# A change to a kernel

A Trainium2 kernel in raw Bass. Each change is traced through the code before it is run; then its result is given, and at the end why.

## The inputs

From the reference program:

~~~python
D_MODEL = 1024
BATCH = 1
SEQ = 1024
DEPTH = 1
N_HEADS = 8
HEAD_DIM = 64
N_KV_HEADS = 2
GROUP = N_HEADS // N_KV_HEADS
ATTN_WIDTH = N_HEADS * HEAD_DIM
KV_WIDTH = 2 * N_KV_HEADS * HEAD_DIM
N_NSA_BRANCHES = 3
CMP_BLOCK = 32
CMP_STRIDE = 16
CMP_HIDDEN = 64
SEL_BLOCK = 64
SEL_TOP_N = 16
WINDOW = 512
Q_BLOCK = 128
POOL_GROUPS = 4
POOL_GROUP_DIM = 128
POOL_WIDTH = POOL_GROUPS * POOL_GROUP_DIM
POOL_WINDOWS = (2, 4, 8, 16)
N_MIXERS = 2
D_FF = 4 * D_MODEL
IN_WIDTH = ATTN_WIDTH + N_NSA_BRANCHES * KV_WIDTH + N_NSA_BRANCHES * N_HEADS + POOL_WIDTH + N_MIXERS * D_MODEL
EPS = 1e-6
NEG = -1e30
FORCE = 1e6
kernel_name = "nsa_pool_gated_hybrid"
_drawn_inputs = setup_inputs
def setup_inputs(seed: int = 0) -> dict:
    key = jax.random.key(seed)
    ks = jax.random.split(key, 16)
    def nrm(k, shape, fan_in):
        return jax.random.normal(k, shape, jnp.float32) * (fan_in ** -0.5)
    def gain(k, shape):
        return 1.0 + 0.02 * jax.random.normal(k, shape, jnp.float32)
    return {
        "x": jax.random.normal(ks[0], (BATCH, SEQ, D_MODEL), jnp.float32),
        "norm1_g": gain(ks[1], (DEPTH, D_MODEL)),
        "w_in": nrm(ks[2], (DEPTH, D_MODEL, IN_WIDTH), D_MODEL),
        "cmp_pe": 0.02 * jax.random.normal(ks[3], (DEPTH, 2, CMP_BLOCK, HEAD_DIM), jnp.float32),
        "cmp_w1": nrm(ks[4], (DEPTH, 2, CMP_BLOCK, HEAD_DIM, CMP_HIDDEN), CMP_BLOCK * HEAD_DIM),
        "cmp_w2": nrm(ks[5], (DEPTH, 2, CMP_HIDDEN, HEAD_DIM), CMP_HIDDEN),
        "w_attn_proj": nrm(ks[6], (DEPTH, ATTN_WIDTH, D_MODEL), ATTN_WIDTH),
        "w_pool": nrm(ks[7], (DEPTH, POOL_GROUPS, POOL_GROUP_DIM, POOL_GROUP_DIM), POOL_GROUP_DIM),
        "pool_scale": gain(ks[8], (DEPTH, POOL_WIDTH)),
        "w_pool_proj": nrm(ks[9], (DEPTH, POOL_WIDTH, D_MODEL), POOL_WIDTH),
        "w_out": nrm(ks[10], (DEPTH, D_MODEL, D_MODEL), D_MODEL),
        "norm2_g": gain(ks[11], (DEPTH, D_MODEL)),
        "w_ff1": nrm(ks[12], (DEPTH, D_MODEL, D_FF), D_MODEL),
        "w_ff2": nrm(ks[13], (DEPTH, D_FF, D_MODEL), D_FF),
        "final_g": gain(ks[14], (D_MODEL,)),
    }
def setup_inputs(seed=0):
    import zlib
    import numpy as np
    out = dict(_drawn_inputs(seed))
    spreads = {}
    factors = {'norm1_g': 4.742,
     'cmp_pe': 200.0,
     'pool_scale': 18.338,
     'norm2_g': 13.312,
     'final_g': 23.653}
    for name, (base, spread) in spreads.items():
        noise = np.random.default_rng([zlib.crc32(name.encode()), seed]).standard_normal(out[name].shape)
        drawn = base * np.exp(spread * noise) if base else spread * noise
        out[name] = __import__('jax').numpy.asarray(drawn.astype(out[name].dtype))
    for name, factor in factors.items():
        out[name] = (out[name] * factor).astype(out[name].dtype)
    return out
~~~

## The kernel

This version passes the check below. Parts that the changes do not touch are left out, as marked.

~~~python
import concourse.bass as bass
from concourse import mybir
from contextlib import ExitStack
def hybrid_trunk(nc, x, norm1_g, w_in, cmp_pe, cmp_w1, cmp_w2, w_attn_proj, w_pool, pool_scale,
                 w_pool_proj, w_out, norm2_g, w_ff1, w_ff2, final_g, out):
    f32 = mybir.dt.float32
    f32r = mybir.dt.float32r
    ALU = mybir.AluOpType
    ACT = mybir.ActivationFunctionType
    P = 128
    S, D = x.shape[1], x.shape[2]
    KT = D // P
    TT = S // P
    HALF = 512
    FF = w_ff1.shape[2]
    HEADS, HD, GROUPS = 8, 64, 2
    GR = HEADS // GROUPS
# ... lines 18 to 29 left out
    U_POOL, U_GATE, U_KC, U_VC, U_KS, U_VS, U_KW, U_VW, U_Q = 0, 4, 5, 6, 7, 8, 9, 10, 11
# ... lines 31 to 35 left out
    HK = KT // 2
    PAIRS = FF // (2 * P)
    RP = 2
    ROUNDS = PAIRS // RP
    I_B11, I_B21, I_T2, I_T1, I_T3, I_B22, I_T4, N_PROD = 0, 1, 2, 3, 4, 5, 6, 7
    QUADS = KT // 4
# ... lines 42 to 46 left out
    HALVES = 2 * KT
# ... lines 48 to 57 left out
    with ctx:
        def sem(name):
            return ctx.enter_context(nc.semaphore(name))
# ... lines 61 to 73 left out
        ident = place("ident", [P, P])
        ones = place("ones", [P, P])
        gcol = place("gcol", [P, GAINS])
        g2, psc, gf = gcol[:, 0:KT], gcol[:, KT:KT + 4], gcol[:, KT + 4:]
        qscale = place("qscale", [P, N1])
        ssum = place("ssum", [P, TT])
        msq = place("msq", [P, TT])
# ... lines 81 to 175 left out
        TAIL = cursor[0]
# ... lines 177 to 187 left out
        TILE = HALF * 4
# ... lines 189 to 210 left out
        sums = [[at(f"csum{b}_{e}", [P, HALF], left[b] if e == 0 else spare[b]) for e in range(2)] for b in range(4)]
# ... lines 212 to 232 left out
        ost = at("ost", [P, 4, D], TAIL)
        sqs = at("sqs", [P, 2, HALF], TAIL + 8 * TILE)
        sqf = at("sqf", [P, 2, HALF], TAIL + 10 * TILE)
        cursor[0] = ARENA + 32768
        xF = place("xF", [P, KT, S])
        psU = ctx.enter_context(nc.psum_tensor("psU", [P, 4, HALF], f32))
        psX = ctx.enter_context(nc.psum_tensor("psX", [P, 4, HALF], f32))
        psS0 = psU[:, 0:2, :].rearrange("p b n -> p (b n)")
        psS1 = psU[:, 2:4, :].rearrange("p b n -> p (b n)")
        proj = nc.dram_tensor("proj_scratch", [N1 * P, S], f32).ap()
# ... lines 243 to 249 left out
        u_done = sem("u_done")
# ... lines 251 to 279 left out
        res = [sem("res0"), sem("res1")]
        pre_ready, op_raw, op_hi, op_lo = sem("pre_ready"), sem("op_raw"), sem("op_hi"), sem("op_lo")
        up_in, dn_in = [sem(f"up_in{c}") for c in range(4)], [sem(f"dn_in{c}") for c in range(4)]
        t_ready, copied, summed = sem("t_ready"), sem("copied"), sem("summed")
        sq_ready = sem("sq_ready")
        sq_sum, ms_done, root2, inv_ready = sem("sq_sum"), sem("ms_done"), sem("root2"), sem("inv_ready")
        relued, squared, hid_hi, hid_lo, hid_sum = sem("relued"), sem("squared"), sem("hid_hi"), sem("hid_lo"), sem("hid_sum")
        st_res, ld_res = sem("st_res"), [sem(f"ld_res{c}") for c in range(4)]
        added = [[sem(f"added{b}_{e}") for e in range(2)] for b in range(4)]
# ... lines 289 to 294 stand in the diff
            return 16 * (n // 2 + 1) + 16 * len(twice)
        def proj_col(n):
            return O_POOL + P * n if n < U_GATE else O_GATE if n == U_GATE else O_GATE - 6 * P + P * (n - U_KC) if n < U_Q \
                else P * (n - U_Q)
        first_block = [0]
# ... lines 300 to 320 left out
        g1b = psU[:, 2:4]
# ... lines 322 to 325 left out
        def up_done(p, i):
            return 2 * N5 + DONE_ROUND * (p // RP) + N_PROD * (p % RP) + i + 1
# ... lines 328 to 340 left out
        def item_done(g):
            r, c = divmod(g, ITEMS)
            k, i = divmod(c, N_PROD)
            return up_done(RP * r + k, i) if k < RP else down_done(r, k - RP, i, 1)
# ... lines 345 to 352 left out
        HID_AT = {I_T2: 0, I_T3: 1, I_B22: 2, I_T4: 3}
        HID_NAME = ("A11", "A22", "A12", "S1")
        HID_LO = ("A11", "A22", "A12", "S2", "S1", "S3", "S4")
        def tokens(c):
            return slice(HALF, 2 * HALF) if c in (1, 3) else slice(0, HALF)
# ... lines 358 to 361 left out
        HI_ORDER = [(name, j) for j in range(HK) for name in ("A11", "S3")] + \
                   [(name, j) for j in range(HK) for name in ("A12", "A22", "S1", "S2", "S4")]
        LO_ORDER = [(name, j) for j in range(HK) for name in ("A11", "S3")] + \
                   [(name, j) for j in range(HK) for name in ("A12", "S2", "S1", "S4", "A22")]
        RAW_ORDER = [("S3", j) for j in range(HK)] + [(name, j) for j in range(HK) for name in ("S1", "S2", "S4")]
        PRODUCTS = (("A11", "X"), ("A12", "Z"), ("S2", "X"), ("S1", "Y"), ("S3", "X"), ("S4", "Y"), ("A22", "X"))
        def up_bank(p, which):
            q = p % RP
            return {"X": psU[:, 2 * (p // RP % 2) + q], "Y": psX[:, q], "Z": psX[:, 2 + q]}[which]
        def down_bank(r, d, which, e):
            return {"X": psU[:, 2 * ((r + 1 + d) % 2) + e], "Y": psX[:, e], "Z": psX[:, 2 + e]}[which]
        def down_place(d, c, e):
            m = 4 * d + 2 * (c in (1, 2)) + e
# ... lines 375 to 380 stand in the diff
        def turn_bank(t, q):
            return psX[:, 2 * (t % 2) + q]
        block = ctx.enter_context(nc.Block())
        @block.sync
        def _(sp):
            def load(n, src, slot):
                sp.wait_ge(w_hi, n - 1)
                sp.wait_ge(w_lo, n - 1)
                sp.dma_start(wraw[:, slot], src).then_inc(w_raw[slot], 16)
# ... lines 390 to 396 left out
            for lo, src in ((0, norm2_g[0]), (KT, pool_scale[0]), (KT + 4, final_g)):
                gain_rows = src.rearrange("(k p) -> k p", p=P)
# ... lines 399 to 405 left out
            def load_unit(n):
                if n < N1:
                    load(n, w_in_u[:, :, bass.ds(proj_col(n), P)], n % 2)
                elif n < N3:
# ... lines 410 to 423 left out
            def load_shifted(dst, unit, s):
                src = rows(unit).rearrange("(g d) t -> d g t", d=HD)
                sp.dma_start(dst[0:HD], src).then_inc(s, 16)
                sp.dma_start(dst[HD:P, :, 0:S - 1], src[:, :, 1:S]).then_inc(s, 16)
            def load_twice(dst, unit, s):
                src = rows(unit).rearrange("(g d) t -> d g t", d=HD)
                for side in range(2):
                    sp.dma_start(dst[side * HD:(side + 1) * HD], src).then_inc(s, 16)
            def load_q(it):
# ... lines 433 to 435 left out
                src = proj[U_Q * P + g * GR * HD:U_Q * P + (g + 1) * GR * HD, i * P:(i + 1) * P]
# ... lines 437 to 538 left out
            def store_res(m):
                for h in range(2):
                    cols = slice(h * HALF, (h + 1) * HALF)
                    sp.wait_ge(res[h], m + 1)
                    sp.dma_start(resid[m * P:(m + 1) * P, cols], xT[:, m, cols]).then_inc(st_res, 16)
# ... lines 544 to 546 left out
            def load_set(n, c):
                r, k = divmod(n, SETS)
                p, d = RP * r + k, k - RP
                half, side = divmod(c, 2)
                if k < RP:
                    src = w_ff1_u[:, HK * half:HK * (half + 1), (2 * p + side) * P:(2 * p + side + 1) * P]
                    dst = raw[c][:]
                else:
                    src = w_ff2_u[:, HK * r + half:HK * (r + 1):2, 4 * P * d + 2 * P * side:4 * P * d + 2 * P * (side + 1)]
                    dst = raw[c][:].rearrange("p (q e) n -> p q (e n)", q=RP)
                sp.dma_start(dst, src).then_inc(up_in[c], 16)
            def load_down(m, split):
                sp.wait_ge(w_lo, split)
                sp.dma_start(raw_dn[m % 4][:], w_ff2_u[:, HK * (ROUNDS - 1):HK * ROUNDS, m * P:(m + 1) * P]).then_inc(dn_in[m % 4], 16)
            N_SETS = SETS * (ROUNDS - 1) + RP
# ... lines 562 to 566 left out
            for n in range(1, N_SETS):
                past = N5 + N_PROD * (n - 1)
                sp.wait_ge(w_lo, past + I_T1 + 1)
                load_set(n, 0)
                sp.wait_ge(t_ready, 4 * n)
                load_set(n, 2)
                sp.wait_ge(w_lo, past + I_T3 + 1)
                load_set(n, 1)
                sp.wait_ge(w_lo, past + I_B22 + 1)
                load_set(n, 3)
# ... lines 577 to 584 stand in the diff
                    sp.wait_ge(added[b][e], 16 * QUADS * (ROUNDS - 1))
            for i in range(HALVES):
                m, cols = i % KT, slice(i // KT * HALF, (i // KT + 1) * HALF)
                if i >= 4:
                    sp.wait_ge(ld_res[i % 4], 16 * (i // 4))
                sp.dma_start(xF[:, m, cols], resid[m * P:(m + 1) * P, cols]).then_inc(ld_res[i % 4], 16)
            for t in range(TT // 2):
                store_out(t)
# ... lines 593 to 599 stand in the diff
            def link(ins):
                count[0] += 1
                ins.then_inc(chain_p, 1)
                pool.wait_ge(chain_p, count[0])
            link(pool.memset(ident[:], 0.0))
            link(pool.affine_select(out=ident[:], in_=ident[:], compare_op=ALU.not_equal, fill=1.0, base=0,
                                    pattern=[[-1, P]], channel_multiplier=1))
            pool.memset(epsb[:], EPS)
            pool.memset(ones[:], 1.0).then_inc(consts, 1)
# ... lines 609 to 648 left out
            for m in range(HK):
                for h in range(2):
                    s = 2 * m + h
                    pool.wait_ge(res[h], m + 1)
                    xs = xT[:, m, h * HALF:(h + 1) * HALF]
                    if m == 0:
                        pool.tensor_tensor(sqa[:, h * HALF:(h + 1) * HALF], xs, xs, ALU.mult).then_inc(sq_sum, 1)
# ... lines 656 to 661 left out
            pool.wait_ge(st_res, 16 * HALVES)
            for r in range(ROUNDS - 1):
                for d in range(QUADS):
                    for c in range(4):
                        for e in range(2):
                            rows, cols = down_place(d, c, e)
                            if c == 3:
                                pool.wait_ge(copied, copied_down(r, d, 3, e))
# ... lines 670 to 672 left out
                            pool.dma_start(resid[rows, cols], sums[b][e][:], accum_op=ALU.add).then_inc(added[b][e], 16)
        @block.scalar
        def _(act):
            def split_hi(n, slot, raw_count, first=False, used=None):
                act.wait_ge(w_raw[slot], raw_count)
                if not first:
                    act.wait_ge(u_done, 2 * (n - 1) if used is None else used)
                nc.scalar.activation(whi[:, slot], wraw[:, slot], ACT.Copy).then_inc(w_hi, 1)
# ... lines 681 to 687 left out
            def root(t):
                act.wait_ge(ss_ready, t + 1)
                nc.scalar.activation(msq[:, t:t + 1], ssum[:, t:t + 1], ACT.Sqrt, scale=1.0 / D, bias=epsb[:]).then_inc(rms_ready, 1)
# ... lines 691 to 774 left out
            def exponentials(it, r, k):
# ... lines 776 to 779 left out
                nc.scalar.activation(PB[it % 2][:, r, lo:hi], PB[it % 2][:, r, lo:hi], ACT.Exp,
                                     scale=2.0 ** -(g * GR + r + 1), bias=nb[:, it % 2, r, k:k + 1],
                                     accum_out=esum[:, it % 2, r, k:k + 1]).then_inc(exp_done, 1)
            def prob_hi(B, kind):
# ... lines 784 to 786 left out
                nc.scalar.activation(pth[:, B % 2], psX[:, B % 2], ACT.Copy).then_inc(pt_hi, 1)
            def out_half(it):
# ... lines 789 to 791 left out
                nc.scalar.activation(otmp[:], psX[HD:P, 2], ACT.Copy).then_inc(o_half, 1)
            def gate_hi(q, h):
                act.wait_ge(u_done, 2 * (NZ + q) + h + 1)
                if q:
                    act.wait_ge(st_z[h], 16 * q)
                nc.scalar.activation(zst[:, h], psX[:, 3], ACT.Tanh, scale=0.5).then_inc(z_ready, 1)
# ... lines 798 to 823 left out
            def part_hi(dst, src):
                nc.scalar.activation(dst, src, ACT.Copy).then_inc(yo_hi, 1)
# ... lines 826 to 835 left out
            def mixed(m, u):
                act.wait_ge(xr_t, m + 1)
                nc.scalar.activation(xT[:, 0:4, bass.ds(P * m, P)],
                                     psX[:, 2 * u].rearrange("p (k t) -> p k t", k=4), ACT.Copy).then_inc(xT_a, 1)
                for h in range(2):
                    act.wait_ge(c_sum, 2 * m + h + 1)
                    nc.scalar.activation(ahi[:, bass.ds(m, 1), h * HALF:(h + 1) * HALF], ct[:, h:h + 1], ACT.Copy,
                                         scale=0.5).then_inc(c_hi, 1)
# ... lines 844 to 848 left out
            def item_hi(g):
                n, i = divmod(g, N_PROD)
                if g < N_LAST:
                    if i in (I_B11, I_B21):
                        act.wait_ge(up_in[2 * i], 16 * (n + 1))
                    if i == I_B22:
                        act.wait_ge(up_in[3], 16 * (n + 1))
                    if i in (I_T1, I_T2, I_T3, I_T4):
                        act.wait_ge(t_ready, 4 * n + {I_T1: 1, I_T2: 2, I_T3: 3, I_T4: 4}[i])
# ... lines 858 to 860 left out
                if g < 2:
                    act.wait_ge(u_done, 2 * (N5 - 1))
                elif g < RING:
                    act.wait_ge(u_done, 2 * N5)
                elif g < N_LAST + RING:
                    act.wait_ge(u_done, item_done(g - RING))
                else:
                    act.wait_ge(u_done, up_done(PAIRS - 1, N_PROD - 1))
                nc.scalar.activation(weights_of(g)[0], raw_of(g), ACT.Copy).then_inc(w_hi, 1)
            def op_high(name, j):
                dst = ops[name, j, 0][:]
                if name in ("S1", "S2", "S4"):
                    act.wait_ge(op_raw, RAW_ORDER.index((name, j)) + 1)
                    nc.scalar.activation(dst, raws[name, j][:], ACT.Copy).then_inc(op_hi, 1)
                elif name == "S3":
                    act.wait_ge(op_raw, RAW_ORDER.index((name, j)) + 1)
                    nc.scalar.activation(dst, raws[name, j][:], ACT.Copy, scale=g2[:, j:j + 1]).then_inc(op_hi, 1)
                else:
                    m, h = {"A11": (j, 0), "A12": (j + HK, 0), "A22": (j + HK, 1)}[name]
                    act.wait_ge(res[h], m + 1)
# ... lines 881 to 886 stand in the diff
            for m in range(KT):
                n = N4 + m
                if m < KT - 1:
                    split_hi(n + 1, (n + 1) % 2, raw_need(n + 1))
                else:
# ... lines 892 to 894 left out
                if m < HK:
                    op_high("A11", j)
                    act.wait_ge(res[1], m + 1)
                    if j < HK - 1:
                        pre_product(j)
                    op_high("S3", j)
                else:
# ... lines 902 to 904 left out
                    square_x(m, 0)
                    op_high("A22", j)
                    if j == HK - 1:
                        item_hi(2)
                    for name in ("S1", "S2"):
# ... lines 910 to 925 stand in the diff
                if d:
                    act.wait_ge(added[b][e], 16 * (QUADS * r + d))
                else:
                    act.wait_ge(hid_sum, 4 * (RP * r + e + 1))
                    act.wait_ge(hid_lo, hid_counts(RP * r + e)[0] + 3)
                nc.scalar.activation(sums[b][e][:], down_bank(r, d, which, e), ACT.Copy).then_inc(copied, 1)
            def hidden_hi(p, c):
                t = sums[SUM_TILE[c]][p % RP][:]
                act.wait_ge(relued, 4 * p + c + 1)
                nc.scalar.activation(t, t, ACT.Square).then_inc(squared, 1)
                if c < 3 or p >= PAIRS - RP:
                    if p == 1 and c == 0:
                        act.wait_ge(st_res, 16 * HALVES)
                    act.wait_ge(squared, 4 * p + c + 1)
                    nc.scalar.activation(hid[HID_NAME[c], p % RP, 0][:], t, ACT.Copy).then_inc(hid_hi, 1)
            def hidden_sums_hi(p, names):
                for name in names:
                    act.wait_ge(hid_sum, 4 * p + ("S1", "S2", "S4", "S3").index(name) + 1)
                    nc.scalar.activation(hid[name, p % RP, 0][:], hid_raw[name, p % RP][:], ACT.Copy).then_inc(hid_hi, 1)
            def root2_of():
                for h in range(2):
                    act.wait_ge(ms_done, 2)
                    nc.scalar.activation(inv2[:, h * HALF:(h + 1) * HALF], psU[:, 2 + h], ACT.Sqrt, scale=1.0 / D, bias=epsb[:]).then_inc(root2, 1)
            for r in range(ROUNDS):
                for k in range(SETS if r < ROUNDS - 1 else RP):
                    p, d = RP * r + k, k - RP
# ... lines 952 to 975 stand in the diff
                cols = slice(h * HALF, (h + 1) * HALF)
                act.wait_ge(res[h], KT + m + 1)
                if m and (i - 2) % KT and i >= 2:
# ... lines 979 to 985 stand in the diff
            def result(t):
# ... lines 987 to 994 stand in the diff
                square_f(i)
                if i == KT + 1:
                    root_f(0)
                if i in (KT + 3, KT + 5):
# ... lines 999 to 1003 left out
        def _(dve):
# ... lines 1005 to 1016 left out
            def normalize(t):
                dve.wait_ge(rms_ready, t + 1)
                nc.vector.reciprocal(msq[:, t:t + 1], msq[:, t:t + 1]).then_inc(rstd_ready, 1)
                dve.wait_ge(rstd_ready, t + 1)
                xs = xt[:, t, :].rearrange("p (h n) -> p h n", h=2)
                nc.vector.scalar_tensor_tensor(out=xs, in0=xs, scalar=msq[:, t:t + 1], in1=g1b,
                                               op0=ALU.mult, op1=ALU.mult).then_inc(xs_ready, 1)
# ... lines 1024 to 1049 left out
            nc.vector.tensor_copy(gcol[:], psU[:, 3, 0:GAINS]).then_inc(gain_ready, 1)
            h_low(7)
            def evac_proj(n, slot, col, reuse=None):
                dve.wait_ge(u_done, 2 * n + 2 if n else 3)
                if reuse is not None:
                    dve.wait_ge(st_proj[slot], reuse)
                nc.vector.tensor_scalar(stage[:, slot, HALF:], psU[:, proj_bank(n, 1)], qscale[:, col], None, ALU.mult).then_inc(ev[1], 1)
# ... lines 1057 to 1072 left out
            def take_y(s):
                k, h = s // 2, s % 2
                ps = wait_misc()
                nc.vector.tensor_scalar(yraw[:, k, h * HALF:(h + 1) * HALF], ps, psc[:, k:k + 1], None,
                                        ALU.mult).then_inc(misc_ev, 1)
# ... lines 1078 to 1082 left out
            def key_lo(b, dst, src):
                dve.wait_ge(k_hi, b + 1)
                nc.vector.tensor_tensor(dst[HD:P], src[HD:P], dst[HD:P].bitcast(f32), ALU.subtract).then_inc(k_ready, 1)
# ... lines 1086 to 1174 left out
            def maxima(it, r):
# ... lines 1176 to 1189 left out
                nc.vector.tensor_tensor_reduce(out=row[:, r, a:b], in0=psS1[:, 0:b - a], in1=TW[:, (WIN_TILES + 1) * P - (b - a):],
                                               scale=1.0, scalar=-3e38, op0=ALU.add, op1=ALU.max, accum_out=mx[:, it % 2, r, 1:2])
# ... lines 1192 to 1252 left out
            for h in range(2):
                cols = slice(h * HALF, (h + 1) * HALF)
                part_lo(ylo[:, :, cols], yraw[:, :, cols], yhi[:, :, cols], h + 1)
            part_lo(olo[:, 0:2], oraw[0][:], ohi[:, 0:2], 3)
            for h in range(2):
                cols = slice(h * HALF, (h + 1) * HALF)
# ... lines 1259 to 1261 left out
            def mix(n, m, u):
# ... lines 1263 to 1275 left out
                for h in range(2):
                    cols = slice(h * HALF, (h + 1) * HALF)
# ... lines 1278 to 1309 left out
            def op_rawly(name, j):
# ... lines 1311 to 1315 left out
                if name == "S1":
                    dve.wait_ge(pre_ready, j + 1)
                    src, other, col, op1 = xT[:, m, HALF:], dst, m, ALU.add
                elif name == "S2":
                    dve.wait_ge(op_raw, RAW_ORDER.index(("S1", j)) + 1)
                    src, other, col, op1 = xT[:, j, 0:HALF], raws["S1", j][:], j, ALU.subtract
                else:
                    dve.wait_ge(op_raw, RAW_ORDER.index(("S2", j)) + 1)
                    src, other, col, op1 = xT[:, m, 0:HALF], raws["S2", j][:], m, ALU.add
                nc.vector.scalar_tensor_tensor(out=dst, in0=src, scalar=g2[:, col:col + 1], in1=other,
                                               op0=ALU.mult, op1=op1).then_inc(op_raw, 1)
            def op_low(name, j):
# ... lines 1328 to 1332 left out
                if name == "S3":
                    src, col = raws[name, j][:], j
                else:
                    col, h = {"A11": (j, 0), "A12": (j + HK, 0), "A22": (j + HK, 1)}[name]
                    src = xT[:, col, h * HALF:(h + 1) * HALF]
                nc.vector.scalar_tensor_tensor(out=lo, in0=src, scalar=g2[:, col:col + 1], in1=hi, op0=ALU.mult,
                                               op1=ALU.subtract).then_inc(op_lo, 1)
            def residual(m, h):
                n, cols = N4 + m, slice(h * HALF, (h + 1) * HALF)
# ... lines 1342 to 1384 left out
            def norm2_factor(h):
                cols = slice(h * HALF, (h + 1) * HALF)
                dve.wait_ge(root2, h + 1)
                nc.vector.reciprocal(inv2[:, cols], inv2[:, cols]).then_inc(inv_ready, 1)
            SUM_BANK = ("Z", "X", "Y", "X")
            def add_up(p, i):
                c = SUM_AT[i]
                t = sums[SUM_TILE[c]][p % RP][:]
                dve.wait_ge(copied, copied_up(p, (0, 2, 1)[c]))
                dve.wait_ge(u_done, up_done(p, i))
                nc.vector.tensor_tensor(t, up_bank(p, SUM_BANK[c]), t, ALU.add).then_inc(summed, 1)
            def relu(p, c):
                r, q = divmod(p, RP)
                t = sums[SUM_TILE[c]][q][:]
                if not p:
                    dve.wait_ge(inv_ready, 1 + c % 2)
                if c == 3:
                    dve.wait_ge(u_done, up_done(p, I_T4))
                    if r:
                        dve.wait_ge(added[3][q], 16 * QUADS * r)
                    src = up_bank(p, "X")
                else:
                    dve.wait_ge(summed, summed_up(p, c))
                    src = t
                nc.vector.scalar_tensor_tensor(out=t, in0=src, scalar=0.0, in1=inv2[:, tokens(c)], op0=ALU.max,
                                               op1=ALU.mult).then_inc(relued, 1)
            def hidden_lo(p, c):
                name = HID_NAME[c]
                done = hid_counts(p)[0] + c + 1
                dve.wait_ge(hid_hi, done)
                nc.vector.tensor_tensor(hid[name, p % RP, 1][:], sums[SUM_TILE[c]][p % RP][:],
                                        hid[name, p % RP, 0][:].bitcast(f32), ALU.subtract).then_inc(hid_lo, 1)
            def hidden_sums(p, names):
                q = p % RP
                a11, a12, a22, a21 = (sums[b][q][:] for b in range(4))
                s1, s2, s3, s4 = (hid_raw[name, q][:] for name in ("S1", "S2", "S3", "S4"))
                for name in names:
                    if name == "S1":
                        dve.wait_ge(squared, 4 * p + 4)
                        nc.vector.tensor_tensor(s1, a21, a22, ALU.add).then_inc(hid_sum, 1)
                    elif name == "S2":
                        dve.wait_ge(hid_sum, 4 * p + 1)
                        nc.vector.tensor_tensor(s2, a11, s1, ALU.subtract).then_inc(hid_sum, 1)
                    elif name == "S3":
                        nc.vector.tensor_tensor(s3, a11, a21, ALU.subtract).then_inc(hid_sum, 1)
                    else:
                        dve.wait_ge(hid_sum, 4 * p + 2)
                        nc.vector.tensor_tensor(s4, a12, s2, ALU.add).then_inc(hid_sum, 1)
            def hidden_sums_lo(p, names):
                q = p % RP
                for name in names:
                    dve.wait_ge(hid_hi, hid_count(p, name))
                    nc.vector.tensor_tensor(hid[name, q, 1][:], hid_raw[name, q][:], hid[name, q, 0][:].bitcast(f32),
                                            ALU.subtract).then_inc(hid_lo, 1)
            def add_down(r, d, i, e):
                c = SUM_AT[i]
                t = sums[SUM_TILE[c]][e][:]
                dve.wait_ge(copied, copied_down(r, d, (0, 2, 1)[c], e))
                dve.wait_ge(u_done, down_done(r, d, i, e))
                nc.vector.tensor_tensor(t, down_bank(r, d, SUM_BANK[c], e), t, ALU.add).then_inc(summed, 1)
            for r in range(ROUNDS):
                for k in range(SETS if r < ROUNDS - 1 else RP):
# ... lines 1447 to 1472 stand in the diff
                                add_down(r, d, i, e)
# ... lines 1474 to 1490 stand in the diff
            def add_square_f(i):
                h, m = divmod(i, KT)
                if m:
                    dve.wait_ge(fin_sq, i + 1)
                    if m > 1:
                        dve.wait_ge(fin_add, i - h - 1)
                    nc.vector.tensor_tensor(sqs[:, h], sqs[:, h], sqf[:, i % 2], ALU.add).then_inc(fin_add, 1)
            def inverse_f(h):
                dve.wait_ge(fin_rms, h + 1)
                nc.vector.reciprocal(msq[:, 4 * h:4 * h + 4], msq[:, 4 * h:4 * h + 4]).then_inc(fin_r, 1)
                dve.wait_ge(fin_r, h + 1)
# ... lines 1502 to 1524 stand in the diff
        @block.tensor
        def _(pe):
            def three(ps, slot, k, w, hi, lo, cols, start, stop):
                nc.tensor.matmul(ps, whi[:, slot, w], hi[:, k, cols], start=start, stop=False)
                nc.tensor.matmul(ps, whi[:, slot, w], lo[:, k, cols], start=False, stop=False)
                return nc.tensor.matmul(ps, wlo[:, slot, w], hi[:, k, cols], start=False, stop=stop)
# ... lines 1531 to 1534 left out
            def part(h, k0, k1, slot, hi, lo, bank, before=None):
                for k in range(k0, k1):
                    if before:
                        before(h, k)
                    last = three(psU[:, bank + h], slot, k, k, hi, lo, slice(h * HALF, (h + 1) * HALF), k == 0, k == KT - 1)
                if k1 == KT:
                    last.then_inc(u_done, 1)
            pe.wait_ge(consts, 1)
            def keep_clock(n):
                for _ in range(n):
                    nc.tensor.matmul(psU[:, 0, 0:P], ident[:], ones[:], start=True, stop=True)
            keep_clock(1)
            pe.wait_ge(g1_in, 16)
            for h in range(2):
                last = nc.tensor.matmul(psU[:, 2 + h], ones[0:1, :], g1row[:, h * HALF:(h + 1) * HALF], start=True, stop=True)
# ... lines 1550 to 1573 left out
            nc.tensor.transpose(psU[:, 3, 0:GAINS], grow[:], ident[0:GAINS, 0:GAINS]).then_inc(gain_t, 1)
# ... lines 1575 to 1584 left out
            def gate_unit(n, slot, before):
                pe.wait_ge(w_lo, n + 1)
                for h in range(2):
                    cols = slice(h * HALF, (h + 1) * HALF)
# ... lines 1589 to 1593 left out
                    last.then_inc(u_done, 1)
# ... lines 1595 to 1821 left out
            def up_product(p, i):
                name, which = PRODUCTS[i]
# ... lines 1824 to 1828 left out
                if i == 0 and r == 0:
                    pe.wait_ge(res[q], KT - 1)
                elif i == 0:
                    pe.wait_ge(copied, copied_down(r - 1, 0, 3, q))
                elif i == I_B21 and r:
                    pe.wait_ge(summed, summed_down(r - 1, 1, 0, q))
                elif i == I_T2:
                    pe.wait_ge(copied, copied_up(p, 0))
                elif i == I_T1 and r:
                    pe.wait_ge(summed, summed_down(r - 1, 1, 2, q))
                elif i == I_T3:
                    pe.wait_ge(copied, copied_up(p, 1))
                elif i == I_B22:
                    pe.wait_ge(copied, copied_up(p, 2))
# ... lines 1843 to 1852 left out
                last.then_inc(u_done, 1)
            def down_product(r, d, i, e):
                name, which = PRODUCTS[i]
# ... lines 1856 to 1862 left out
                elif i == 0 and r:
                    pe.wait_ge(copied, copied_down(r - 1, 1, 3, e))
# ... lines 1865 to 1868 left out
                elif i == I_T2:
                    pe.wait_ge(copied, copied_down(r, d, 0, e))
                elif i == I_T1:
                    pe.wait_ge(summed, summed_down(r, 0, 2, e) if d else summed_up(RP * r + e, 2))
                elif i == I_T3:
                    pe.wait_ge(copied, copied_down(r, d, 1, e))
                elif i == I_B22:
                    pe.wait_ge(copied, copied_down(r, d, 2, e))
# ... lines 1877 to 1879 left out
                for q in range(RP):
# ... lines 1881 to 1884 left out
                    nc.tensor.matmul(ps, hi[:, w], a, start=first and q == 0, stop=False, skip_group_check=more)
                    nc.tensor.matmul(ps, hi[:, w], b, start=False, stop=False, skip_group_check=more)
                    last = nc.tensor.matmul(ps, lo[:, w], a, start=False, stop=q == RP - 1, skip_group_check=more)
                last.then_inc(u_done, 1)
            def down_part(g, h, ps, first):
                hi, lo = weights_of(g)
                for k in range(HK):
                    q, t = divmod(k, 2)
                    name = (("A11", "A12"), ("S1", "A22"))[h][t]
                    if first:
                        pe.wait_ge(hid_lo, hid_count(RP * (ROUNDS - 1) + q, name))
# ... lines 1896 to 1899 left out
                last.then_inc(u_done, 1)
            def norm2_sums():
                pe.wait_ge(sq_sum, 2 * KT)
                for h in range(2):
                    nc.tensor.matmul(psU[:, 2 + h], ones[:], sqa[:, h * HALF:(h + 1) * HALF], start=True, stop=True).then_inc(ms_done, 1)
            for r in range(ROUNDS):
                for p in range(RP * r, RP * (r + 1)):
                    for i in range(N_PROD):
                        up_product(p, i)
                        if p == 0 and i == I_T2:
                            norm2_sums()
                if r == ROUNDS - 1:
                    break
                for d in range(QUADS):
                    for i in range(N_PROD):
                        for e in range(2):
# ... lines 1916 to 1941 stand in the diff
                if i < KT:
                    pe.wait_ge(w_lo, N5 + N_LAST + i + 1)
                if i < 2:
                    pe.wait_ge(copied, copied_down(ROUNDS - 2, 1, 3, i))
                elif i < 4:
                    pe.wait_ge(relued, 4 * (PAIRS - RP + i - 2) + 4)
                else:
                    pe.wait_ge(res[(i - 4) // KT], KT + (i - 4) % KT + 1)
                down_part(N_LAST + i % KT, h, psU[:, i % 4], i % KT == 0)
                if i == KT + 1:
                    square_sums(0)
                if KT + 2 <= i < KT + 6:
                    last_turn(i - KT - 2, 0, KT)
# ... lines 1955 to 1966 stand in the diff
def kernel(**inputs):
    import numpy as _np
    import concourse.bacc as _bacc
    from concourse import mybir as _mybir
    from concourse.bass_utils import run_bass_kernel_spmd as _run
# ... lines 1972 to 1984 left out
~~~

## The check

Each version is built for the chip and then run in the instruction-level simulator with its race detector on. The run must end, and the outputs must be finite and agree with the reference within bounds. A version can fail by a data race, a semaphore race, a deadlock, NaN or inf, wrong values, a read of memory that it has not written, or a refusal by the build. The simulator fills memory that was never written with NaN and refuses most reads of bytes that still belong to an earlier tile. The race detector takes semaphore waits and drains, with what follows from them, as order. Queue order serves between TensorE's matmuls and transposes, except in the row-tile case below; on another engine it does not order a compute instruction's write after an earlier compute instruction's read, whatever the distance. It also counts as data races, when nothing orders them, two engines on one PSUM bank and 32-partition quadrant, reads included; two matmuls from different row tiles of one tiling mode into one bank and quadrant; and two Pool instructions in which different Q7 cores both read or both write the same 16 partitions, the cores being counted from each operand's start partition. A wait on an engine's compute instruction covers its earlier compute instructions. Most reads of SBUF or PSUM bytes last written under another tensor's name are refused, padding included.

## Change 1, to the kernel above

~~~diff
--- before.py
+++ after.py
@@ -289,6 +289,7 @@
         fin_sq, fin_x, fin_add = sem("fin_sq"), sem("fin_x"), sem("fin_add")
         fin_ss, fin_rms, fin_r, fin_t = sem("fin_ss"), sem("fin_rms"), sem("fin_r"), sem("fin_t")
         fin_o = [sem("fin_oV"), sem("fin_oA")]
+        fin_last = sem("fin_last")
         st_out = [sem(f"st_out{c}") for c in range(4)]
         def raw_need(n):
             twice = [c for c in range(N3, N4 + 1) if c <= n and c % 2 == n % 2]
@@ -375,6 +376,8 @@
             return slice(m * P, (m + 1) * P), tokens(c)
         def fin_bank(t):
             return (psU if t >= 6 else psX)[:, 2 * (t % 2):2 * (t % 2) + 2].rearrange("p b n -> p (b n)")
+        def fin_half(t, c):
+            return (psU if t >= 6 else psX)[:, 2 * (t % 2) + c]
         TURNS = (0, 1, 2, 3, 4, 5, 7, 6)
         def sum_bank(h):
             return psU[:, 0, 0:4] if h else psX[:, 3, 0:4]
@@ -577,8 +580,10 @@
             for m in range(KT):
                 load_down(m, N5 + N_LAST - N_PROD + (I_T3, I_T3, I_T4, I_T4)[m] + 1 if m < 4 else N5 + N_LAST + m - 4 + 1)
             def store_out(t):
-                sp.wait_ge(fin_o[t % 2], t // 2 + 1)
-                sp.dma_start(out[0, t * P:(t + 1) * P, :], ost[:, t % 4]).then_inc(st_out[t % 4], 16)
+                for c in range(2):
+                    cols = slice(c * HALF, (c + 1) * HALF)
+                    sp.wait_ge(fin_o[t % 2], 2 * (t // 2) + c + 1)
+                    sp.dma_start(out[0, t * P:(t + 1) * P, cols], ost[:, t % 4, cols]).then_inc(st_out[t % 4], 16)
             sp.wait_ge(u_done, up_done(PAIRS - 1, N_PROD - 1))
             for b in range(4):
                 for e in range(2):
@@ -593,7 +598,7 @@
             for t in range(TT // 2, TT):
                 store_out(t)
             for c in range(4):
-                sp.wait_ge(st_out[c], 32)
+                sp.wait_ge(st_out[c], 64)
         @block.gpsimd
         def _(pool):
             count = [0]
@@ -881,6 +886,14 @@
                     nc.scalar.activation(dst, xT[:, m, h * HALF:(h + 1) * HALF], ACT.Copy, scale=g2[:, m:m + 1]).then_inc(op_hi, 1)
             def pre_product(j):
                 nc.scalar.activation(raws["S1", j][:], xT[:, j, HALF:], ACT.Copy, scale=g2[:, j:j + 1]).then_inc(pre_ready, 1)
+            COPY_AT = {0: (0, "X"), I_T2: (1, "X"), I_T1: (2, "Y"), I_T4: (3, "X")}
+            def copy_up(p, i):
+                r, q = divmod(p, RP)
+                b, which = COPY_AT[i]
+                act.wait_ge(u_done, up_done(p, i))
+                if r:
+                    act.wait_ge(added[b][q], 16 * QUADS * r)
+                nc.scalar.activation(sums[b][q][:], up_bank(p, which), ACT.Copy).then_inc(copied, 1)
             def square_x(m, h):
                 act.wait_ge(sq_sum, 2 * m + h)
                 nc.scalar.activation(sqt[:], xT[:, m, h * HALF:(h + 1) * HALF], ACT.Square).then_inc(sq_ready, 1)
@@ -910,16 +923,9 @@
                         op_high(name, j)
                     if j == HK - 1:
                         item_hi(3)
+                        copy_up(0, 0)
                     op_high("S4", j)
                     square_x(m, 1)
-            COPY_AT = {0: (0, "X"), I_T2: (1, "X"), I_T1: (2, "Y"), I_T4: (3, "X")}
-            def copy_up(p, i):
-                r, q = divmod(p, RP)
-                b, which = COPY_AT[i]
-                act.wait_ge(u_done, up_done(p, i))
-                if r:
-                    act.wait_ge(added[b][q], 16 * QUADS * r)
-                nc.scalar.activation(sums[b][q][:], up_bank(p, which), ACT.Copy).then_inc(copied, 1)
             def copy_down(r, d, i, e):
                 b, which = COPY_AT[i]
                 act.wait_ge(u_done, down_done(r, d, i, e))
@@ -952,24 +958,23 @@
                     for i in range(N_PROD):
                         g = item(r, N_PROD * k + i)
                         tail = i == 0 and 1 <= k <= RP and r < ROUNDS - 1
-                        if k < RP and i in (0, I_T2, I_T1):
+                        if k < RP and i in (0, I_T2, I_T1) and p + i:
                             copy_up(p, i)
-                        if tail:
+                        if tail and k == RP:
                             hidden_sums_hi(p - 1, ("S2", "S1"))
                         if k >= RP and i in COPY_AT:
                             for e in range(2):
                                 copy_down(r, d, i, e)
-                        if tail:
+                        if tail and k == RP:
                             hidden_sums_hi(p - 1, ("S3", "S4"))
                         item_hi(g + RING)
+                        if tail and k < RP:
+                            hidden_sums_hi(p - 1, ("S2", "S1", "S3", "S4"))
                         if p == 0 and i == I_T2:
                             root2_of()
-                        if p == 0 and i == I_B22:
+                        if p == 0 and i == I_T3:
                             hidden_hi(p, 0)
-                        if p == 0 and i == I_T4:
-                            for c in (1, 2, 3):
-                                hidden_hi(p, c)
-                        if k < RP and p and i in HID_AT:
+                        if k < RP and i in HID_AT and p + HID_AT[i]:
                             hidden_hi(p, HID_AT[i])
             def square_f(i):
                 h, m = divmod(i, KT)
@@ -979,7 +984,8 @@
                     act.wait_ge(fin_add, (i - 2) - (i - 2) // KT)
                 nc.scalar.activation(sqf[:, i % 2] if m else sqs[:, h], xF[:, m, cols], ACT.Square).then_inc(fin_sq, 1)
                 act.wait_ge(fin_sq, i + 1)
-                nc.scalar.activation(xF[:, m, cols], xF[:, m, cols], ACT.Copy, scale=gf[:, m:m + 1]).then_inc(fin_x, 1)
+                if i < HALVES - 1:
+                    nc.scalar.activation(xF[:, m, cols], xF[:, m, cols], ACT.Copy, scale=gf[:, m:m + 1]).then_inc(fin_x, 1)
             def root_f(h):
                 act.wait_ge(fin_ss, h + 1)
                 nc.scalar.activation(msq[:, 4 * h:4 * h + 4], sum_bank(h), ACT.Sqrt, scale=1.0 / D, bias=epsb[:]).then_inc(fin_rms, 1)
@@ -987,8 +993,10 @@
                 act.wait_ge(fin_r, t // 4 + 1)
                 act.wait_ge(fin_t, TURNS.index(t) + 1)
                 if t >= 4:
-                    act.wait_ge(st_out[t % 4], 16)
-                nc.scalar.activation(ost[:, t % 4], fin_bank(t), ACT.Copy, scale=msq[:, t:t + 1]).then_inc(fin_o[1], 1)
+                    act.wait_ge(st_out[t % 4], 32)
+                for c in range(2):
+                    nc.scalar.activation(ost[:, t % 4, c * HALF:(c + 1) * HALF], fin_half(t, c), ACT.Copy,
+                                         scale=msq[:, t:t + 1]).then_inc(fin_o[1], 1)
             for m in range(RING, KT):
                 item_hi(N_LAST + m)
             for i in range(HALVES):
@@ -1447,26 +1455,22 @@
                     p, d = RP * r + k, k - RP
                     for i in range(N_PROD):
                         g = item(r, N_PROD * k + i)
-                        if i == 0 and 1 <= k <= RP and r < ROUNDS - 1:
+                        tail = i == 0 and 1 <= k <= RP and r < ROUNDS - 1
+                        if tail and k == RP:
                             hidden_sums(p - 1, ("S1", "S2", "S4"))
-                            if k == RP:
-                                hidden_sums_lo(p - 1, ("S2", "S1"))
+                            hidden_sums_lo(p - 1, ("S2", "S1"))
                             hidden_sums(p - 1, ("S3",))
+                        if tail:
                             item_lo(g - 1 + RING)
                             combine(g - 1 + RING)
                         if k < RP and i in SUM_AT:
                             if i != I_T4:
                                 add_up(p, i)
-                            if p:
+                            if p == 0 and i == I_T3:
+                                relu(p, 0)
+                            if p or i != I_B21:
                                 relu(p, SUM_AT[i])
-                        if p == 0 and i == I_B22:
-                            relu(p, 0)
-                        if p == 0 and i == I_T4:
-                            for c in (1, 2, 3):
-                                relu(p, c)
                         if k < RP and i == I_T4:
-                            if not p:
-                                hidden_lo(p, 1)
                             hidden_lo(p, 2)
                         if k >= RP and i in SUM_AT and i != I_T4:
                             for e in range(2):
@@ -1474,17 +1478,16 @@
                         if k >= RP or i != I_T4 or r == ROUNDS - 1:
                             item_lo(g + RING)
                             combine(g + RING)
-                        if i == 0 and 1 <= k <= RP and r < ROUNDS - 1:
-                            if k < RP:
-                                hidden_sums_lo(p - 1, ("S2", "S1"))
+                        if tail and k < RP:
+                            hidden_sums(p - 1, ("S1", "S2", "S4", "S3"))
+                            hidden_sums_lo(p - 1, ("S2", "S1"))
+                        if tail:
                             hidden_sums_lo(p - 1, ("S3", "S4"))
-                        if p == 0 and i in (I_T1, I_T3):
-                            norm2_factor(i == I_T3)
-                        if p == 0 and i == I_B22:
+                        if p == 0 and i in (I_T2, I_T1):
+                            norm2_factor(i == I_T1)
+                        if k < RP and i == (I_T2 if p else I_T3):
                             hidden_lo(p, 0)
-                        if k < RP and p and i == I_T2:
-                            hidden_lo(p, 0)
-                        if k < RP and p and i == I_T3:
+                        if k < RP and i == I_T3:
                             hidden_lo(p, 1)
                         if k < RP and i == I_T4 and r == ROUNDS - 1:
                             hidden_lo(p, 3)
@@ -1502,23 +1505,29 @@
             def result(t):
                 dve.wait_ge(fin_t, TURNS.index(t) + 1)
                 if t >= 4:
-                    dve.wait_ge(st_out[t % 4], 16)
-                nc.vector.tensor_scalar(ost[:, t % 4], fin_bank(t), msq[:, t:t + 1], None, ALU.mult).then_inc(fin_o[0], 1)
+                    dve.wait_ge(st_out[t % 4], 32)
+                for c in range(2):
+                    nc.vector.tensor_scalar(ost[:, t % 4, c * HALF:(c + 1) * HALF], fin_half(t, c), msq[:, t:t + 1], None,
+                                            ALU.mult).then_inc(fin_o[0], 1)
             for m in range(RING, KT):
                 item_lo(N_LAST + m)
             for i in range(HALVES):
                 m, h = i % KT, i // KT
                 cols = slice(h * HALF, (h + 1) * HALF)
+                if i == HALVES - 1:
+                    add_square_f(i - 1)
                 dve.wait_ge(ld_res[i % 4], 16 * (i // 4 + 1))
                 dve.wait_ge(u_done, last_done(i))
                 nc.vector.tensor_tensor(xF[:, m, cols], psU[:, i % 4], xF[:, m, cols], ALU.add).then_inc(res[h], 1)
-                if i:
+                if 0 < i < HALVES - 1:
                     add_square_f(i - 1)
                 if i == KT + 2:
                     inverse_f(0)
                 if i in (KT + 3, KT + 5):
                     result(i - KT - 3)
-            add_square_f(HALVES - 1)
+            dve.wait_ge(res[1], 2 * KT)
+            dve.wait_ge(fin_add, 2 * (KT - 1) - 1)
+            nc.vector.tensor_scalar(sqf[:, 0], xF[:, KT - 1, HALF:], gf[:, KT - 1:KT], None, ALU.mult).then_inc(fin_last, 1)
             inverse_f(1)
             for t in (4, 6):
                 result(t)
@@ -1916,26 +1925,40 @@
                             down_product(r, d, i, e)
             def last_turn(t, k0, k1):
                 h = t // 4
-                if k0 == 0:
-                    if t == 1:
+                for k in range(k0, k1):
+                    if t == 1 and k == 0:
                         pe.wait_ge(fin_rms, 1)
-                    elif 2 <= t < 6:
-                        pe.wait_ge(fin_o[t % 2], t // 2)
-                    elif t >= 6:
-                        pe.wait_ge(res[1], KT + (6 if t == 6 else 8))
-                    if t == 6:
+                    elif 2 <= t < 6 and k == 0:
+                        pe.wait_ge(fin_o[t % 2], 2 * (t // 2))
+                    elif t == 7 and k % 4 == 0:
+                        pe.wait_ge(res[1], KT + 7 + k // 4)
+                    elif t == 6 and k == 4:
+                        pe.wait_ge(res[1], KT + 6)
+                    elif t == 6 and k == 0:
                         pe.wait_ge(fin_rms, 2)
-                for k in range(k0, k1):
-                    pe.wait_ge(fin_x, KT * h + k + 1)
-                    last = nc.tensor.transpose(fin_bank(t)[:, k * P:(k + 1) * P], xF[:, k, t * P:(t + 1) * P], ident[:])
-                if k1 == KT:
+                    if h and k == KT - 1:
+                        pe.wait_ge(fin_last, 1)
+                        src = sqf[:, 0, (t - 4) * P:(t - 3) * P]
+                    else:
+                        pe.wait_ge(fin_x, KT * h + k + 1)
+                        src = xF[:, k, t * P:(t + 1) * P]
+                    last = nc.tensor.transpose(fin_bank(t)[:, k * P:(k + 1) * P], src, ident[:])
+                if k1 == (KT // 2 if t == 6 else KT):
                     last.then_inc(fin_t, 1)
             def square_sums(h):
-                pe.wait_ge(fin_add, (KT - 1) * (h + 1))
+                pe.wait_ge(fin_add, (KT - 1) * (h + 1) - h)
                 if h:
                     pe.wait_ge(res[1], KT + 5)
                 for t in range(4):
-                    last = nc.tensor.matmul(sum_bank(h)[:, t:t + 1], sqs[:, h, t * P:(t + 1) * P], ones[:, 0:1], start=True, stop=True)
+                    last = nc.tensor.matmul(sum_bank(h)[:, t:t + 1], sqs[:, h, t * P:(t + 1) * P], ones[:, 0:1], start=h == 0 or t == 0, stop=True,
+                                            skip_group_check=h == 1)
+                if not h:
+                    last.then_inc(fin_ss, 1)
+            def last_square_sums():
+                pe.wait_ge(fin_sq, HALVES)
+                for t in range(4):
+                    last = nc.tensor.matmul(sum_bank(1)[:, t:t + 1], sqf[:, 1, t * P:(t + 1) * P], ones[:, 0:1], start=False, stop=True,
+                                            skip_group_check=True)
                 last.then_inc(fin_ss, 1)
             for i in range(HALVES):
                 h = i // KT
@@ -1955,12 +1978,16 @@
                 if i == HALVES - 2:
                     last_turn(4, 0, 6)
                     last_turn(5, 0, 6)
-            last_turn(7, 0, 7)
+            for t in (4, 5):
+                last_turn(t, 6, 7)
             square_sums(1)
-            last_turn(4, 6, KT)
-            last_turn(5, 6, KT)
-            last_turn(7, 7, KT)
-            last_turn(6, 0, KT)
+            last_turn(7, 0, 4)
+            last_turn(6, 4, 7)
+            last_turn(7, 4, 7)
+            last_square_sums()
+            for t in (4, 5, 7, 6):
+                last_turn(t, 7, KT)
+            last_turn(6, 0, 4)
 _INS = ['x', 'norm1_g', 'w_in', 'cmp_pe', 'cmp_w1', 'cmp_w2', 'w_attn_proj', 'w_pool', 'pool_scale',
         'w_pool_proj', 'w_out', 'norm2_g', 'w_ff1', 'w_ff2', 'final_g']
 _OUTS = [((1, 1024, 1024), 'float32')]
~~~

### Trace

1. Hunks in order.
- New semaphore `fin_last`.
- `fin_half(t, c)`: one bank of the pair in `fin_bank(t)`.
- `store_out`: two half-row DMAs per t, waits on `fin_o`, `st_out` now 32 per t; final wait 64.
- ACT: `copy_up` moved earlier; `copy_up(0, 0)` issued in the last `m` step, before `op_high("S4", j)`.
- ACT loop: order of `hidden_sums_hi`, `hidden_hi`, `copy_up`.
- `square_f`: the last `fin_x` scale (i=15) dropped.
- `result` on ACT and DVE: two half instructions, `st_out` wait 32.
- DVE loop: order of relu, sums, `norm2_factor`, `hidden_lo`.
- DVE final loop: `add_square_f(14)` before the add of i=15; then a `tensor_scalar` into `sqf[:, 0]`, incrementing `fin_last`.
- PE: `last_turn` by k, `square_sums` split, `last_square_sums`, new tail order.

2. Output counts. ACT takes odd t, DVE even t, each giving two increments per t. `fin_o[t % 2] >= 2*(t//2)+c+1`: t=0 gives 1, 2; t=2 gives 3, 4; t=6 gives 7, 8. DVE result order: 0, 2 in the loop, then 4, 6. Store order is 0..7. ACT odd: 1, 3, then presumably 5, 7; those calls are in a left-out region. `st_out[t%4]`: 32 after t<4, 64 at the end. The wait of 32 before `result(t>=4)` is met only by both half stores of t-4, because the next increments on that semaphore depend on that result. Two DMAs on one semaphore wait for the full total, so the check is sound.

3. `last_turn` waits. For t in 2..5 at k=0: `fin_o[t % 2] >= 2*(t//2)`: t=2 needs 2, meaning result(0) both halves; t=4 needs 4, meaning result(2). t=2 uses psX banks 0:2, as t=0 does; t=4 psX 0:2; t=3, 5 psX 2:4. Consistent. For t=1: psX[2:4], while `sum_bank(0)` is psX[:,3,0:4]; the wait on `fin_rms` 1 covers the Sqrt read.

4. t=7 and t=6: psU 2:4 and psU 0:2. `sum_bank(1)` is psU[:,0,0:4]. Last product part banks are `psU[:, i % 4]`: i=12→0, 13→1, 14→2, 15→3. `res[1]` counts: KT from residual, then i=8..15 give 9..16, that is KT+1+(i-8). i=12 → KT+5=13; i=13 → 14; i=14 → 15; i=15 → 16.
`square_sums(1)` waits KT+5: bank 0 evacuated. t=7: k=0 waits KT+7 = 15, bank 2 free; k=4 waits KT+8 = 16, bank 3 free (columns k*128 with k=4 start in the second bank). t=6, k=4 (bank 1) waits KT+6=14. t=6, k=0 (bank 0) waits `fin_rms` 2, since Sqrt reads sum_bank(1). All consistent.

5. Completion for t=6: `last_turn(6, 4, 7)`, then (6,7,8), then (6,0,4). The increment condition is `k1 == KT//2` for t=6, only the last call; `last_turn(6,7,8)` has k1=8≠4. For t=7: calls (0,4), (4,7), (7,8); k1=4 is compared with KT=8, so only the last increments. t=4: (0,6), (6,7), (7,8) once. `fin_t` order is 4, 5, 7, 6, and TURNS is (0,1,2,3,4,5,7,6). Right. When `last_turn(6,0,4)` ends, earlier k 4..7 were issued earlier on PE and complete in order.

6. PSUM flags. `square_sums(1)`: t=0 has start=True, which clears bank 0; t=1..3 have start=False and meet clear bits in their columns, so they overwrite. `last_square_sums` has start=False and accumulates: the written bits of columns 0..3 stay set if nothing starts in bank 0 in between. In between come `last_turn(7,0,4)` (psU bank 2), (6,4,7) (bank 1), (7,4,7) (bank 3). None is bank 0. Then t=4, 5, 7, 6 at k=7 touch psX, psX, psU bank 3, psU bank 1. Fine. Does each matmul contribute 128 tokens × 1 column, output partitions 128? Yes, so all quadrants are covered.

7. What do the sums hold? `sqs[:,1]` must be the squares of m=0..6 and `sqf[:,1]` those of m=7 (i=15, `sqf[:, 15 % 2]` = sqf[:,1]). `square_sums(1)` waits `fin_add >= 7*2-1 = 13`. Counts: i=1..7 give 7, i=9..14 give 6, total 13. `add_square_f(14)`: m=6, waits `fin_sq` 15 and `fin_add >= 14-1-1=12`, the twelfth being i=13. Fine. i=15 no longer calls `add_square_f`. `last_square_sums` waits `fin_sq` 16: ACT's square of i=15. Complete.

8. Is `add_square_f(i-1)` still run for every i from 1 to 15? `0 < i < 15` runs add_square_f(0..13); at i=15 it runs 14 before the add. Yes. Deadlock by order: add_square_f(14) needs `fin_sq` 15, which needs ACT square_f(14), which needs `res[1]` 15, the DVE add of i=14, already issued. ACT's square_f(14) waits `fin_add >= 12 - 1 = 11`; done earlier. Also ACT's other work in the loop comes between, with result(3) at i=KT+5 = 13. No cycle.
PE products for i=15 do not depend on DVE's i=15 add: bank 3 previously held i=11, `res[1]` KT+4. Fine.

9. `sqf[:, 0]` write by DVE. Readers of sqf[:,0]: add_square_f(14) on DVE reads `sqf[:, 0]`; DVE waits `fin_add >= 2*7-1=13`, covering that read. Writers: ACT square_f(14), which `fin_sq` 15 orders inside add_square_f(14). Does square_f(15) write sqf[:,1]? Yes. It waits `fin_add >= 13-1 = 12`: i-2=13, the read of sqf[:,1] by add 13. The count at 13 is 7+5=12. Good.
Source `xF[:, 7, HALF:]`: DVE waits `res[1] >= 2*KT = 16`, the same-engine RAW fenced. ACT's square_f(15) reads xF[:,7] concurrently, read against read.

10. `fin_last` users: `h and k == KT-1`, t=4..7, `src = sqf[:, 0, (t-4)*P:(t-3)*P]`. For t=7: 384..512. Right half. For h=1, `fin_x` for k ≤ 6: `KT+k+1` up to 15, and ACT increments 15 times (i=0..14). Good. `xF[:, k, t*P...]` for h=1, t=4 is column 512. gf index 7 matches. Dtype: f32 in both; `sqf` is placed by `at` with default dtype as `sqs`. Transposes of f32 already occur.

11. PE tail deadlock. After i=15: last_turn(4,6,7) waits `fin_x` 15: ACT scaled i=14. square_sums(1) needs `fin_add` 13. last_turn(7,4,7) needs res[1] 16, the DVE add of i=15 after last products. last_square_sums needs fin_sq 16. k=7 needs fin_last: DVE waits res 16 and fin_add 13. DVE then `inverse_f(1)` needs `fin_rms` 2, from ACT's root_f(1) needing `fin_ss` 2. `fin_ss`: `square_sums(0)` increments 1, `last_square_sums` 2. root_f(1) then reads psU bank 0, while PE writes banks 1 and 3 and psX. last_turn(6,0,4) waits fin_rms 2. No cycle.

12. PSUM collisions by half reads: result(7) on ACT reads psU 2 and 3; PE then writes psU 1, 0 for t=6. result(6) on DVE waits fin_t 8. `fin_half` for t=4: psX 0, 1. Nothing else. ACT's `msq` columns 4..7: both results read after `fin_r`; DVE result(t) follows inverse_f's own wait on fin_r.

13. Now the earlier ACT hunk: `copy_up(0,0)` before `op_high("S4", 3)`. It waits `u_done >= up_done(0,0)`, product A11·X of p=0. Does that product need anything ACT issues later? A11 operands hi/lo: `op_high("A11")` issued for m<HK. B11 weights: `item_hi(0)`, `item_hi(1)` and 2, 3 issued by this point. PE order: up_product(0,0) waits `res[0] >= KT-1 = 7`. DVE's A11 lo is in LO_ORDER first. `res[0]` 7 is the residual for m=6, before. But PE must also finish its main-loop work through N5 (up to `2*N5` in u_done), and the mix/out projections; the last unit m=7's waits lie in left-out lines. At m=7 ACT has issued A22 at j=3, waiting `res[1] >= 8`, which already needs PE's last unit. So u_done 2*N5 is reached without later ACT work. After that, weights lo for item 0 come from DVE.

14. Does DVE reach item_lo(0) without later ACT work? DVE's `op_low`/`op_rawly` sequencing is left out; `op_rawly("S4")` needs only DVE; `op_low("S4")` needs `op_hi` of S4, ACT after copy_up. Should item_lo(0) come after op_low S4 on DVE, a cycle arises; items g<2 wait only `2*(N5-1)`, so they are early, as `item_hi(g<2)`. LO_ORDER puts the lo of S4 before A22; item 0's place stays unseen. `square_x(7,1)` now follows the copy, and `norm2_sums` runs only after I_T2, position 2 of PE; product 0 does not need it.

15. Does the destination `sums[0][0]` overlap live bytes? It sits at `left[0]`, a tile address chosen in left-out lines. Before, copy_up(0,0) came after op_high S4 and square_x(7,1) on ACT; now it precedes them. If `left[0]` is the place of `raws["S4", …]`, `sqt` or another operand raw still to be read, the early write would clobber it. The original ran copy_up with no wait on Pool's sq_sum or DVE's op_low reads, only u_done up_done(0,0), so any DVE or Pool reader there would already lack an order. A reader on ACT itself (S4 raws, xT for m=7) is a separate matter: queue order does not order a write after an earlier read on ACT, so the old placement with ACT readers would have been a race too. Thus those bytes were free at up_done(0,0). Only an ACT write followed by another engine could differ; none is named in the printed lines.

16. ACT p=0 loop order: `p + i` excludes only p=0,i=0. item order I_B11, I_B21, I_T2(2), I_T1(3), I_T3(4), I_B22(5), I_T4(6). `copied` count order unchanged: copy_up(0,0) first. At i=2: copy_up(0,2), item_hi, root2_of, waits ms_done 2. DVE at i=2: `norm2_factor(0)` reading root2 1, and at i=3 norm2_factor(1). root2_of writes inv2 halves from psU 2, 3. For p=0, up bank X is psU[0], q=1 psU[1]: fine.

17. p=0 i=4 (I_T3): ACT runs hidden_hi(0,0) then hidden_hi(0, 1) by `p + HID_AT[4]` = 1. At i=2, HID_AT=0 with p=0 is skipped. i=5: hidden 2; i=6: hidden 3. ACT order 0,1,2,3: `relued` 1, 2, 3, 4. DVE: SUM_AT is left out; from use, SUM_AT[i] gives relu classes: `p or i != I_B21` suggests SUM_AT covers I_B21 (c=0), I_T3 (c=1), I_B22 (c=2), I_T4 (c=3). At i=4: add_up(0,4), relu(0,0), relu(0,1). relu waits `inv_ready` 1 + c%2: c=1 needs 2, from norm2_factor(1) at i=3. Good. relu(0,0) needs summed from i=1. Its bank Z add waits copied.
Is B21's add at i=1 before relu? Yes. hidden_lo(0,0) and (0,1) at i=4 follow item_lo; `hid_hi` counts come from ACT's i=4 hidden_hi. ACT's item_hi(g+RING) precedes; its wait item_done(g) is a PE product, whose own waits are copied and weights already issued. PE's I_B22 needs copied_up 2, ACT at i=3.

18. tail at k=1 (p-1=0), DVE: item_lo(g-1+RING) and combine first, then add/relu, then item_lo(g+RING), then hidden_sums S1,S2,S4,S3 and lo of S2,S1,S3,S4. ACT: copy_up, item_hi, then hidden_sums_hi S2,S1,S3,S4. `hid_sum` index map ("S1","S2","S4","S3") matches production order. hidden_sums_hi S2 then S1 matches hid_hi counts previously S2,S1,S3,S4. `hidden_sums` for S3: needs a11 and a21 squared; S1's wait `squared` 4p+4 precedes on DVE. hid_lo order on DVE: hidden_lo(p-1,2) earlier, then S2, S1, S3, S4: unchanged relative. But does the combine wait on t_ready stay consistent? Item order unchanged.

19. Overwrite hazards: with k=1 the tail reads sums[*][0] of p-1=0, while copy_up(1,i) writes sums[*][1]. No clash. For the k==RP tail, p-1 odd, q=1, order as before. copy_down at d=0, i=0 overwrites sums[0][0] waiting `hid_sum >= 4*(RP*r+1)`, and `hid_lo` for A-parts; with hid_sum order kept this still covers. hid buffers for p=0: `hid[name, 0]` written earlier than before by p=0 c=0..2; at r=0 nothing reads earlier contents except bytes aliased to resid/xT; `p == 1 and c == 0` waits st_res before writing hid[...,1]. For p=0, hid[A11,0] is written after relu(0,0), formerly at I_B22, now at I_T3. If hid[·,0,0] aliases an operand (A-tiles still read by up products), the earlier write would race; previously hidden_hi(0,0) was at i=5 on ACT after item_hi(g+RING), waiting item_done(5). Operands are read again by p=1 through all products, so aliasing an operand was impossible. xT blocks or sqt/sqa remain possible: ms_done orders sqa.

20. Weighing: the printed counts and banks all agree. The riskiest access is the accumulating `start=False` sum in psU bank 0 after banks 1..3 are transposed, closed by `start=h == 0 or t == 0` with no other start in bank 0 before `last_turn(6, 0, 4)`'s wait on `fin_rms` 2. What could still fail is the early `copy_up(0, 0)` on ACT against unseen DVE order (deadlock) or unseen aliasing (race). A pass is forecast.

Verdict before the run: it passes the check (chance of passing: 75 in 100).

### Result

The version passed the check. It also gave the right result on a Trainium2 chip.

## Why change 1 passed

A near version failed with a semaphore race:

~~~text
SemaphoreRace: DVE (I-8134) increments semaphore 235:fin_x from 15 to 16 and is not ordered after PE (I-16150)'s wait for it >= 15, which can be met by Activation (I-4413) (incremented it to 15) and also by this update: on hardware the wait may pass after either.
~~~

From that version to this one:

~~~diff
--- before.py
+++ after.py
@@ -290,4 +290,5 @@
         fin_ss, fin_rms, fin_r, fin_t = sem("fin_ss"), sem("fin_rms"), sem("fin_r"), sem("fin_t")
         fin_o = [sem("fin_oV"), sem("fin_oA")]
+        fin_last = sem("fin_last")
         st_out = [sem(f"st_out{c}") for c in range(4)]
         def raw_need(n):
@@ -1527,5 +1528,5 @@
             dve.wait_ge(res[1], 2 * KT)
             dve.wait_ge(fin_add, 2 * (KT - 1) - 1)
-            nc.vector.tensor_scalar(sqf[:, 0], xF[:, KT - 1, HALF:], gf[:, KT - 1:KT], None, ALU.mult).then_inc(fin_x, 1)
+            nc.vector.tensor_scalar(sqf[:, 0], xF[:, KT - 1, HALF:], gf[:, KT - 1:KT], None, ALU.mult).then_inc(fin_last, 1)
             inverse_f(1)
             for t in (4, 6):
@@ -1936,6 +1937,10 @@
                     elif t == 6 and k == 0:
                         pe.wait_ge(fin_rms, 2)
-                    pe.wait_ge(fin_x, KT * h + k + 1)
-                    src = sqf[:, 0, (t - 4) * P:(t - 3) * P] if h and k == KT - 1 else xF[:, k, t * P:(t + 1) * P]
+                    if h and k == KT - 1:
+                        pe.wait_ge(fin_last, 1)
+                        src = sqf[:, 0, (t - 4) * P:(t - 3) * P]
+                    else:
+                        pe.wait_ge(fin_x, KT * h + k + 1)
+                        src = xF[:, k, t * P:(t + 1) * P]
                     last = nc.tensor.transpose(fin_bank(t)[:, k * P:(k + 1) * P], src, ident[:])
                 if k1 == (KT // 2 if t == 6 else KT):
@@ -1946,5 +1951,6 @@
                     pe.wait_ge(res[1], KT + 5)
                 for t in range(4):
-                    last = nc.tensor.matmul(sum_bank(h)[:, t:t + 1], sqs[:, h, t * P:(t + 1) * P], ones[:, 0:1], start=True, stop=True)
+                    last = nc.tensor.matmul(sum_bank(h)[:, t:t + 1], sqs[:, h, t * P:(t + 1) * P], ones[:, 0:1], start=h == 0 or t == 0, stop=True,
+                                            skip_group_check=h == 1)
                 if not h:
                     last.then_inc(fin_ss, 1)
~~~

The change moves the last scaling, `xF[:, KT - 1, HALF:]` into `sqf[:, 0]`, from ACT to DVE. The near version failed at this instruction's completion signal.

ACT increments `fin_x` for i=0 to 14, under `if i < HALVES - 1`, so 15 times. For h=1 PE waits `KT * h + k + 1`, at most 15 for k=6. For k=7 it takes the other branch, `pe.wait_ge(fin_last, 1)`.

The near version let the DVE instruction increment `fin_x`. DVE waits only `res[1] >= 2 * KT` and `fin_add >= 2 * (KT - 1) - 1`, which is 13. That follows the square of i=14 (`fin_sq` 15) but not the scale of i=14, which ACT issues after it. DVE's increment could therefore arrive while ACT stood at 14, and PE's wait for 15 would pass before `xF[:, 6]` was scaled. The message names this pair: DVE, 15 to 16, against PE's wait for 15.

A separate `fin_last` gives each of these two waits one engine's increments. The deciding rule is in the message: an increment that can meet a wait and is ordered neither after it nor after the increments that it counted is a semaphore race when another engine's increment can meet that wait too. In the kernel before change 1, ACT made all 16 `fin_x` increments itself, in its own order.

The repair also replaced `start=True` in `square_sums` by `start=h == 0 or t == 0`. The message does not concern that line. By the Trainium skill's page on PSUM, each such start clears the written bits of the whole bank, so in the near version the accumulating matmuls of `last_square_sums` would have overwritten columns 0 to 2 instead of adding to them; step 6 checked this for the version that passed.

The trace in hindsight. The forecast was right. Step 10 decided it for the new signal: ACT increments `fin_x` 15 times and k=7 waits on `fin_last`. It counted correctly, but never asked whether two engines could meet one wait.

Step 15 is false: "with no wait on Pool's sq_sum or DVE's op_low reads, only u_done up_done(0,0)". Before the change, `square_x(m, 1)` at m=7 waited `sq_sum` >= 15, and `op_high("S4", j)` at j=3 waited `op_raw` >= 16, both before `copy_up(0, 0)`. So the bytes of `sums[0][0]` were not shown free at that count. Step 18 also places an add and a relu in the tail at k=1, but the tail is at i=0, which by step 17's own reading is not in `SUM_AT`; nothing in the verdict rests on it.

Steps 2, 8, 13, 14, 15, 17 and 19 leaned on left-out lines. The pass settles, for this checker, the doubts about aliasing of the early copy and about DVE's order.

To carry over. When one of a series of producers moves to another engine, check that it does not increment the semaphore whose intermediate counts a third engine waits on, unless its increment is ordered after those waits or after the increments that they count; otherwise it needs a semaphore of its own.
